# A change to a kernel

A Trainium2 kernel in Tile for eight cores. Each change is traced through the code before it is run; then its result is given, and at the end why.

## The reference

~~~python
import jax, jax.numpy as jnp
from jax import lax
import numpy as np
D_MODEL = 1024
BATCH = 1
SEQ = 1024
DEPTH = 1
GRID_W = 64
D_MIX = D_MODEL
D_CONV = D_MIX // 2
D_ATTN = D_MIX - D_CONV
HEAD_DIM = 64
N_HEADS = D_ATTN // HEAD_DIM
CONV_WIDTH = 31
NA_ROWS = 8
NA_COLS = 16
D_FF = -(-8 * D_MODEL // (3 * 256)) * 256
D_IN = 2 * D_CONV + 3 * D_ATTN
EPS = 1e-6
kernel_name = "hybrid_conformer_conv_neighbourhood_attn_block"
def rms_norm(x, g):
    xf = x.astype(jnp.float32)
    y = xf * lax.rsqrt(jnp.mean(xf * xf, axis=-1, keepdims=True) + EPS)
    return (y * g.astype(jnp.float32)).astype(x.dtype)
def layer_norm(x, g, b):
    xf = x.astype(jnp.float32)
    mu = jnp.mean(xf, axis=-1, keepdims=True)
    xc = xf - mu
    y = xc * lax.rsqrt(jnp.mean(xc * xc, axis=-1, keepdims=True) + EPS)
    return (y * g.astype(jnp.float32) + b.astype(jnp.float32)).astype(x.dtype)
def conformer_conv(a, gate, dw_kernel, dw_bias, ln_g, ln_b):
    u = a * jax.nn.sigmoid(gate)
    pad = CONV_WIDTH // 2
    y = lax.conv_general_dilated(
        u, dw_kernel[:, None, :], window_strides=(1,), padding=[(pad, pad)],
        dimension_numbers=("NWC", "WIO", "NWC"), feature_group_count=u.shape[-1])
    y = y + dw_bias
    y = layer_norm(y, ln_g, ln_b)
    return jax.nn.silu(y)
def neighbourhood_attention(q, k, v, rpb):
    B, S, H, Dh = q.shape
    rows = S // GRID_W
    kh = min(NA_ROWS, rows)
    kw = NA_COLS
    qg = q.reshape(B, rows, GRID_W, H, Dh)
    kg = k.reshape(B, rows, GRID_W, H, Dh)
    vg = v.reshape(B, rows, GRID_W, H, Dh)
    cols = jnp.arange(GRID_W)
    col_start = jnp.clip(cols - kw // 2, 0, GRID_W - kw)
    col_idx = col_start[:, None] + jnp.arange(kw)[None, :]
    col_bias_idx = col_idx - cols[:, None] + (NA_COLS - 1)
    scale = Dh ** -0.5
    def row_block(r):
        row_start = jnp.clip(r - kh // 2, 0, rows - kh)
        q_r = lax.dynamic_index_in_dim(qg, r, axis=1, keepdims=False)
        k_rows = lax.dynamic_slice_in_dim(kg, row_start, kh, axis=1)
        v_rows = lax.dynamic_slice_in_dim(vg, row_start, kh, axis=1)
        k_win = k_rows[:, :, col_idx]
        v_win = v_rows[:, :, col_idx]
        s = jnp.einsum("bqhd,brqchd->bhqrc", q_r, k_win,
                       preferred_element_type=jnp.float32) * scale
        row_bias_idx = row_start + jnp.arange(kh) - r + (NA_ROWS - 1)
        bias = rpb[:, row_bias_idx][:, :, col_bias_idx]
        s = s + jnp.transpose(bias, (0, 2, 1, 3))[None].astype(jnp.float32)
        p = jax.nn.softmax(s, axis=(-2, -1))
        return jnp.einsum("bhqrc,brqchd->bqhd", p.astype(v_win.dtype), v_win)
    out = lax.map(row_block, jnp.arange(rows))
    return jnp.moveaxis(out, 0, 1).reshape(B, S, H * Dh)
def setup_float32(seed: int = 0) -> dict:
    key = jax.random.key(0)
    ks = jax.random.split(key, 16)
    f32 = jnp.float32
    n = lambda k, shape, s: (jax.random.normal(k, shape, f32) * s).astype(f32)
    return {
        "x": n(ks[0], (BATCH, SEQ, D_MODEL), 1.0),
        "norm1_g": 1.0 + n(ks[1], (DEPTH, D_MODEL), 0.02),
        "w_in": n(ks[2], (DEPTH, D_MODEL, D_IN), D_MODEL ** -0.5),
        "q_norm_g": 1.0 + n(ks[3], (DEPTH, HEAD_DIM), 0.02),
        "k_norm_g": 1.0 + n(ks[4], (DEPTH, HEAD_DIM), 0.02),
        "rpb": n(ks[5], (DEPTH, N_HEADS, 2 * NA_ROWS - 1, 2 * NA_COLS - 1), 0.1),
        "dw_kernel": n(ks[6], (DEPTH, CONV_WIDTH, D_CONV), CONV_WIDTH ** -0.5),
        "dw_bias": n(ks[7], (DEPTH, D_CONV), 0.02),
        "conv_ln_g": 1.0 + n(ks[8], (DEPTH, D_CONV), 0.02),
        "conv_ln_b": n(ks[9], (DEPTH, D_CONV), 0.02),
        "w_out": n(ks[10], (DEPTH, D_MIX, D_MODEL), D_MIX ** -0.5),
        "norm2_g": 1.0 + n(ks[11], (DEPTH, D_MODEL), 0.02),
        "w_gate": n(ks[12], (DEPTH, D_MODEL, D_FF), D_MODEL ** -0.5),
        "w_up": n(ks[13], (DEPTH, D_MODEL, D_FF), D_MODEL ** -0.5),
        "w_down": n(ks[14], (DEPTH, D_FF, D_MODEL), D_FF ** -0.5),
    }
def reference_float32(x, norm1_g, w_in, q_norm_g, k_norm_g, rpb, dw_kernel, dw_bias,
              conv_ln_g, conv_ln_b, w_out, norm2_g, w_gate, w_up, w_down):
    B, S, _ = x.shape
    splits = [D_CONV, 2 * D_CONV, 2 * D_CONV + D_ATTN, 2 * D_CONV + 2 * D_ATTN]
    for l in range(DEPTH):
        h = rms_norm(x, norm1_g[l])
        z = h @ w_in[l]
        a, gate, q, k, v = jnp.split(z, splits, axis=-1)
        conv_out = conformer_conv(a, gate, dw_kernel[l], dw_bias[l],
                                  conv_ln_g[l], conv_ln_b[l])
        q = rms_norm(q.reshape(B, S, N_HEADS, HEAD_DIM), q_norm_g[l])
        k = rms_norm(k.reshape(B, S, N_HEADS, HEAD_DIM), k_norm_g[l])
        v = v.reshape(B, S, N_HEADS, HEAD_DIM)
        attn_out = neighbourhood_attention(q, k, v, rpb[l])
        mix = jnp.concatenate([conv_out, attn_out], axis=-1)
        x = x + mix @ w_out[l]
        h = rms_norm(x, norm2_g[l])
        x = x + (jax.nn.silu(h @ w_gate[l]) * (h @ w_up[l])) @ w_down[l]
    return x
_drawn_inputs = setup_float32
def setup_float32(seed=0):
    import zlib
    import numpy as np
    out = dict(_drawn_inputs(seed))
    spreads = {}
    factors = {'norm1_g': 5.151,
     'q_norm_g': 8.0,
     'k_norm_g': 8.0,
     'rpb': 5.783,
     'dw_bias': 11.391,
     'conv_ln_g': 19.796,
     'conv_ln_b': 19.197,
     'norm2_g': 4.093}
    for name, (base, spread) in spreads.items():
        noise = np.random.default_rng([zlib.crc32(name.encode()), seed]).standard_normal(out[name].shape)
        drawn = base * np.exp(spread * noise) if base else spread * noise
        out[name] = __import__('jax').numpy.asarray(drawn.astype(out[name].dtype))
    for name, factor in factors.items():
        out[name] = (out[name] * factor).astype(out[name].dtype)
    return out
def setup_inputs():
    return {k: jnp.asarray(v).astype(jnp.bfloat16) for k, v in setup_float32(0).items()}
def reference(**inputs):
    out = reference_float32(**{k: v.astype(jnp.float32) for k, v in inputs.items()})
    return jax.tree.map(lambda v: v.astype(jnp.bfloat16), out)
~~~

## The kernel

This version passes the check below.

~~~python
import re
import ml_dtypes
import numpy as np
import concourse.bass as bass
from concourse import mybir
from concourse.libnrt import (
    PhysicalAddress,
    get_dma_mask_from_physical,
    logical_to_physical_core_id,
)
G = [list(range(8))]
BF = mybir.dt.bfloat16
F32 = mybir.dt.float32
ACT = mybir.ActivationFunctionType
ALU = mybir.AluOpType
AX = mybir.AxisListType
POOL = mybir.EngineType.Pool
SP = mybir.EngineType.SP
AE = mybir.EngineType.Activation
EPS = 1e-6
NEG = -1e30
def input_shard_spec():
    every = ("core_a", "core_b", "hbm")
    return {
        "rpb": (None, every, None, None),
        "dw_kernel": (None, None, every),
        "dw_bias": (None, every),
        "w_gate": (None, None, "hbm"),
        "w_up": (None, None, "hbm"),
        "w_down": (None, None, "hbm"),
    }
def phys(arm, r):
    lg = arm.logical
    return logical_to_physical_core_id(lg - lg % 8 + r, arm.node_id_4 & 1, trn_type="TRN2")
def route(arm, r):
    dst = phys(arm, r)
    pa = PhysicalAddress.from_phys(dst, node_id=arm.node_id_4)
    return dict(
        pid=pa.pnc,
        routing_id=arm.pa.rid,
        dma_engine_mask=get_dma_mask_from_physical(arm.pa.phys, dst),
    )
def n_inc(arm, src, dst):
    return bin(get_dma_mask_from_physical(phys(arm, src), phys(arm, dst))).count("1")
def bc(ap, dims):
    return bass.AP(tensor=ap.tensor, offset=ap.offset, ap=[list(ap.ap[0])] + [list(d) for d in dims])
ORDER = (
    "zqk1_0:P zag0_0:P zag1_0:P zag0_1:P zag1_1:P zqk1_1:P zag0_2:P zqk1_2:P zag1_2:P zag1_3:P tg1:A "
    "zag0_3:P zqk1_3:P tg0:A U1:D qsq1:A zqk0_0:P U0:D zqk0_1:P loadL:A uc1_0:P pss1:P uc0_1:D zqk0_2:P "
    "uc0_3:P uc1_1:D uc1_2:P zqk0_3:P Ln1:A uc1_3:D zv1_0:P uc0_2:P qsq0:A zv1_1:P zv1_2:P pss0:P uc0_0:P "
    "Ex1:A cv0:P k1:D Ln0:A cv3:P Ex0:A q1:D cv1:P k0:D co3:A s7:P s5:P co0:A sb7:D zv1_3:P co1:A sb5:D "
    "cv2:P on1:A p7:A q0:D s4:P sb4:D s6:P co2:A zv0_0:P s1:P bc:P p5:A s3:P rd7:D sb1:D s2:P p4:A n7:P "
    "s0:P sb3:D zv0_1:P zv0_2:P p1:A rd5:D rd4:D zv0_3:P p3:A sb6:D pm:P rd1:D n4:P xc:D T7:P pb7:A rd3:D "
    "T4:P n5:P xq:D p6:A v7:P n3:P pb4:A sb2:D T5:P pvv:P rd6:D lnv:D on0:A T3:P n1:P sb0:D v4:P p2:A "
    "T1:P n6:D lnr:P p0:A T6:P pln:P pb5:D pb1:A rd2:D n2:P v5:P pb6:D rd0:D yc1:D v6:P n0:P v1:P pb3:A "
    "yc0:D T2:P T0:P yt1:D loadS:A pb2:D v3:P pb0:D v2:P si1:A sa1:D v0:P sa0:A xc23_0:P yt0:D xc23_1:P "
    "xc23_3:P ba:P xc23_2:P si0:A xc01_2:P xc01_0:P xc01_1:P xc01_3:P xa0:P xa1:P x2_0:D xa2:P x2_1:D "
    "tr0:P h2_0:D tr1:P xa3:P h2_1:D x2_2:D gu0:P tr2:P x2_3:D gu1:P h2_2:D tr3:P h2_3:D gu2:P gu3:P "
).split()
BANKS = (
    "zag0:1 zqk0:3 qss0:2 zv0:1 po0:1 zag1:2 zqk1:0 qss1:2 zv1:1 po1:3 s0:0 pT0:7 s1:3 pT1:1 s2:5 pT2:0 "
    "s3:4 pT3:7 s4:0 pT4:2 s5:2 pT5:4 s6:2 pT6:0 s7:0 pT7:3 pc:4 pm:4 pvv:6 pln:6 px0:7 ph0:7 px1:3 ph1:3 "
    "px2:0 ph2:0 px3:1 ph3:0 gu0:7 gu1:6 gu2:4 pw:4 pp:5 pb:6 xT0:6 xT1:7 pk:7 pR2:1 gu3:0 gu4:7 gu5:6 "
    "gu6:4 gu7:0 gu8:7 gu9:6 gu10:4 pd0:2 pd1:3 pd2:2 pd3:3 pd4:2 "
).split()
def constants():
    ident = np.eye(128, dtype=np.float32)
    p = np.arange(128)
    jbig = (p[:, None] + np.arange(248)[None, :] == 183).astype(np.float32)
    blk = (p[:, None] // 64 == p[None, :] // 64).astype(np.float32)
    i2 = (p[:, None] % 32 == np.arange(32)[None, :]).astype(np.float32)
    qr, qc = p // 8, p % 8
    st = np.clip(qr - 4, 0, 8)
    kr = np.arange(16)
    row = np.where((kr[None] >= st[:, None]) & (kr[None] < st[:, None] + 8), 0.0, NEG)
    u = np.arange(24)
    col = np.where((u[None] >= qc[:, None]) & (u[None] <= qc[:, None] + 15), 0.0, NEG)
    rest = np.concatenate([jbig, blk, i2, row, col], axis=1).astype(np.float32)
    return ident.astype(ml_dtypes.bfloat16), rest.astype(ml_dtypes.bfloat16)
def kernel(tc, ins, outs):
    nc = tc.nc
    x, w_in, out = ins["x"][0], ins["w_in"][0], outs[0][0]
    c_ident, c_rest = constants()
    d_ident = nc.inline_tensor(c_ident, name="c_ident")
    d_rest = nc.inline_tensor(c_rest, name="c_rest")
    bank_of = dict(kv.split(":") for kv in BANKS)
    with tc.sbuf_pool(name="sb", bufs=1) as sb, tc.psum_pool(name="ps", bufs=1) as ps, \
            tc.sbuf_pool(name="wk", bufs=2) as wk:
        def T(shape, dt, name):
            return sb.tile(shape, dt, name=name)
        def PS(shape, dt, name):
            return ps.tile(shape, dt, name=name, tag="b" + bank_of[name])
        ident = T([128, 128], BF, "ident")
        rest = T([128, 248 + 128 + 32 + 16 + 24], BF, "rest")
        jbig, blk1 = rest[:, 0:248], rest[:, 248:376]
        i2, rowm, colm = rest[:, 376:408], rest[:, 408:424], rest[:, 424:448]
        xown = T([128, 1024], BF, "xown")
        xt = T([128, 1024], BF, "xt")
        win = T([128, 8, 5, 64], BF, "win")
        prg = T([8, 128], BF, "prg")
        prm = T([53, 128], BF, "prm")
        prm2 = T([47, 2, 4, 32], BF, "prm2")
        f2 = T([128, 24], BF, "f2")
        wo = T([128, 8, 1024], BF, "wo")
        wg = T([128, 8, 1408], BF, "wg")
        wu = T([128, 8, 1408], BF, "wu")
        wd = T([128, 22, 512], BF, "wd")
        ho = T([128, 4, 256], BF, "ho")
        hT = [T([128, 8, 256], BF, f"hT{i}") for i in range(4)]
        mixc = T([128, 4, 128], BF, "mixc")
        mixa = T([128, 4, 128], BF, "mixa")
        x2res = T([128, 2, 512], BF, "x2res")
        h2o = T([128, 8, 128], BF, "h2o")
        h2p = T([128, 8, 128], BF, "h2p")
        rp2 = T([128, 128], F32, "rp2")
        act = T([128, 11, 256], BF, "act")
        actp = T([128, 11, 256], BF, "actp")
        fin = T([128, 8, 1024], BF, "fin")
        ACTP = [(0, 4), (4, 8), (8, 11)]
        with tc.collective(
            replica_groups=G,
            shared_outs=[hT[0][:], hT[1][:], hT[2][:], hT[3][:], mixc[:], mixa[:], x2res[:], h2p[:], rp2[:], actp[:], fin[:]],
            sems=15,
        ) as cc:
            s_c, s_a, s_h, s_x, s_r = cc.sems[0:5]
            s_act = cc.sems[5:8]
            s_f = cc.sems[8:11]
            s_z = cc.sems[11:15]
            wiv = w_in.rearrange("(k p) (g n) -> p k g n", p=128, g=5)
            def ld(o, i):
                return nc.sync.dma_start(out=o, in_=i)
            def ldw(g):
                ld(win[:, :, g, :], wiv[:, :, g, bass.ds(pid * 64, 64)])
            xv = x.rearrange("(r cb c) d -> cb r c d", r=16, cb=8)
            for arm in tc.SwitchCoreId([SP], n=128):
                ld(xt[:], xv[arm.logical % 8])
            nc.scalar.dma_start(out=ident[:], in_=d_ident[:, :])
            nc.scalar.dma_start(out=prg[:], in_=ins["norm1_g"][0].rearrange("(k p) -> k p", p=128))
            nc.scalar.preload_act_table_set("natural_log_exp_and_others")
            pid = nc.sync.partition_id()
            for g in range(4):
                ldw(g)
            par = nc.sync.snap(pid % 2)
            opar = nc.sync.snap(1 - par)
            nc.vector.memset(prm2[:], 0.0)
            nc.vector.memset(prm[:], 0.0)
            nc.vector.memset(f2[:], 0.0)
            def ldq(o, i):
                return nc.gpsimd.dma_start(out=o, in_=i)
            rp = ins["rpb"][0, 0]
            dw = ins["dw_kernel"][0]
            for g in range(2):
                ldq(prm2[8:39, g], bass.AP(tensor=dw.tensor, offset=dw.offset + 32 * g, ap=[[64, 31], [0, 4], [1, 32]]))
            ldq(rest[:], d_rest[:, :])
            ldq(f2[0:120, :], bass.AP(tensor=rp.tensor, offset=rp.offset, ap=[[31, 15], [1, 8], [1, 24]]))
            for h in range(2):
                ldq(prm[0:1, 64 * h:64 * h + 64], ins["q_norm_g" if h == 0 else "k_norm_g"][:, :])
            db = ins["dw_bias"][0]
            ld(prm[2:6, :], bass.AP(tensor=db.tensor, offset=db.offset, ap=[[16, 4], [0, 8], [1, 16]]))
            ld(prm[36:44, :], ins["norm2_g"][0].rearrange("(k p) -> k p", p=128))
            for i, nm in enumerate(("conv_ln_g", "conv_ln_b")):
                ld(prm[44 + 4 * i:48 + 4 * i, :], ins[nm][0].rearrange("(r a p) -> a r p", r=8, a=4))
            wov = ins["w_out"][0].rearrange("(h r a p) n -> h a r p n", h=2, r=8, a=4)
            def ld_wo():
                nc.gpsimd.memset(win[0:1, 0, 4, 0:2], 0.0)
                nc.gpsimd.memset(wo[0:1, :, 0:2], 0.0)
                ldw(4)
                for h in range(2):
                    for a in range(4):
                        ld(wo[:, 4 * h + a, :], wov[h, a])
                ld(xown[:], x.rearrange("(p c) d -> c p d", c=8)[bass.ds(pid, 1)].squeeze(0))
            gv = ins["w_gate"][0].rearrange("(k p) n -> p k n", p=128)
            uv = ins["w_up"][0].rearrange("(k p) n -> p k n", p=128)
            FFC = [(0, 256), (256, 640), (640, 1024), (1024, 1408)]
            def ld_ff(c):
                lo, hi = FFC[c]
                ld(wg[:, :, lo:hi], gv[:, :, lo:hi])
                ld(wu[:, :, lo:hi], uv[:, :, lo:hi])
            def ld_ff_after(c):
                lo = FFC[c][0]
                nc.gpsimd.memset(wg[0:1, 0, lo:lo + 2], 0.0)
                nc.gpsimd.memset(wu[0:1, 0, lo:lo + 2], 0.0)
                ld_ff(c)
            epsb = T([128, 1], F32, "epsb")
            nc.vector.memset(epsb[:], EPS)
            identf = T([128, 128], F32, "identf")
            mhalf = T([128, 1], F32, "mhalf")
            nc.vector.memset(mhalf[:], -0.5)
            avg = T([128, 128], BF, "avg")
            nc.vector.memset(avg[:], 1.0 / 512)
            ones_v = T([128, 8, 128], BF, "ones_v")
            nc.vector.memset(ones_v[:, :, 64:128], 1.0)
            qT = T([128, 1024], BF, "qT")
            kT = T([128, 1024], BF, "kT")
            nc.vector.memset(qT[64:128, :], 0.0)
            nc.vector.memset(kT[64:128, :], 0.0)
            U = T([128, 2, 2, 132], BF, "U")
            nc.vector.memset(U[:, :, :, 0:2], 0.0)
            nc.vector.memset(U[:, :, :, 130:132], 0.0)
            gcol = T([128, 8], F32, "gcol")
            pcol = T([128, 53], F32, "pcol")
            ssq = T([128, 2], F32, "ssq")
            rx = T([128, 1], F32, "rx")
            gq = T([128, 1], F32, "gq")
            gk = T([128, 1], F32, "gk")
            M = wd[:, 0:10, :].rearrange("p a b -> p (a b)")
            kp = T([128, 2, 44], BF, "kp")
            bedge = T([128, 3, 128], BF, "bedge")
            bint = T([128, 3, 128], BF, "bint")
            def z_mm(pz, g, h, kq):
                for kk in range(2):
                    hv = hT[kq][:, :, 128 * kk:128 * kk + 128]
                    if g == 0:
                        rhs = hv.rearrange("p b (r c) -> p r b c", r=16)[:, 8 * h:8 * h + 8]
                        dst = pz[:].rearrange("p (r b c) -> p r b c", r=8, b=8)
                    else:
                        rhs = hv[:, 4 * h:4 * h + 4]
                        dst = pz[:].rearrange("p (a b) -> p a b", a=4)
                    nc.tensor.matmul(
                        dst, lhsT=win[:, 2 * kq + kk, g:g + 2, :].rearrange("p a b -> p (a b)"), rhs=rhs,
                        start=(kq == 0 and kk == 0), stop=(kq == 3 and kk == 1))
            tile = {}
            def psum(name, shape, dt=F32):
                if name not in tile:
                    tile[name] = PS(shape, dt, name)
                return tile[name]
            srca = T([64, 8, 128], BF, "srca")
            srcc = T([128, 4, 128], BF, "srcc")
            xc = T([128, 4, 128], BF, "xc")
            xq = T([128, 4, 128], BF, "xq")
            yc = T([128, 4, 128], F32, "yc")
            cs = T([128, 4, 128], BF, "cs")
            lnv = T([128, 1], F32, "lnv")
            lnr = T([128, 1], F32, "lnr")
            x2 = T([128, 1024], BF, "x2")
            def W(shape, dt, name, tag, bufs):
                if name not in tile:
                    tile[name] = wk.tile(shape, dt, name=name, tag=tag, bufs=bufs)
                return tile[name]
            def copy(eng, dst, src):
                if eng == "A":
                    nc.scalar.activation(dst, src, ACT.Copy)
                else:
                    nc.vector.tensor_copy(out=dst, in_=src)
            def op_zag(i, e, part):
                z_mm(psum(f"zag{i}", [128, 512]), 0, i, part)
            def op_zqk(i, e, part):
                z_mm(psum(f"zqk{i}", [128, 512]), 2, i, part)
            def op_tg(i, e):
                nc.scalar.activation(W([64, 512], F32, f"tg{i}", "tg", 2)[:], tile[f"zag{i}"][64:128, :], ACT.Tanh, scale=0.5)
            def op_U(i, e):
                nc.vector.scalar_tensor_tensor(W([64, 512], BF, f"u{i}", "u", 2)[:], tile[f"tg{i}"][:], 1.0,
                                               tile[f"zag{i}"][0:64, :], ALU.add, ALU.mult)
            def op_uc(i, e, ph):
                uv = tile[f"u{i}"][:].rearrange("p (m h f) -> p f h m", h=2, f=4)
                for g in range(2):
                    (nc.gpsimd if e == "P" else nc.vector).tensor_copy(
                        out=U[32 * ph:32 * ph + 32, g, :, 2 + 64 * i:66 + 64 * i], in_=uv[32 * g:32 * g + 32, ph])
            def op_loadL(i, e):
                nc.scalar.preload_act_table_set("natural_log_exp_and_others")
            def op_loadS(i, e):
                nc.scalar.preload_act_table_set("silu_and_others")
            def op_qsq(i, e):
                nc.scalar.activation(W([128, 512], BF, f"qsq{i}", "qsq", 2)[:], tile[f"zqk{i}"][:], ACT.Square)
            def op_pss(i, e):
                nc.tensor.matmul(psum(f"qss{i}", [128, 512])[:], lhsT=blk1, rhs=tile[f"qsq{i}"][:], start=True, stop=True)
            def op_Ln(i, e):
                nc.scalar.activation(W([128, 512], F32, f"qR{i}", "f512", 2)[:], tile[f"qss{i}"][:], ACT.Ln,
                                     scale=1.0 / 64, bias=epsb[:])
            def op_Ex(i, e):
                nc.scalar.activation(tile[f"qR{i}"][:], tile[f"qR{i}"][:], ACT.Exp, scale=-0.5)
            def qk_ap(i, dst, g, lo):
                nc.vector.scalar_tensor_tensor(dst[0:64, 512 * i:512 * i + 512], tile[f"zqk{i}"][lo:lo + 64, :],
                                               g[lo:lo + 64, :], tile[f"qR{i}"][lo:lo + 64, :], ALU.mult, ALU.mult)
            def op_q(i, e):
                qk_ap(i, qT, gq, 0)
            def op_k(i, e):
                qk_ap(i, kT, gk, 64)
            def op_zv(i, e, j):
                pv = psum(f"zv{i}", [128, 4, 64])
                for k in range(8):
                    nc.tensor.matmul(pv[:, j, :], lhsT=hT[k // 2][:, 4 * i + j, 128 * (k % 2):128 * (k % 2) + 128],
                                     rhs=win[:, k, 4, :], start=(k == 0), stop=(k == 7))
            def op_on(i, e):
                copy(e, ones_v[:, 4 * i:4 * i + 4, 0:64], tile[f"zv{i}"][:])
            def op_cv(q, e):
                pc = psum("pc", [128, 4, 128])
                for d in range(10):
                    f, o = divmod(d - 4, 2)
                    nc.tensor.matmul(pc[:, q, :], lhsT=M[:, 1280 * q + 128 * d:1280 * q + 128 * d + 128],
                                     rhs=U[:, q // 2, o, 2 + f:130 + f], start=(d == 0), stop=(d == 9))
            def op_co(q, e):
                if e == "A":
                    nc.scalar.activation(srcc[:, q, :], tile["pc"][:, q, :], ACT.Identity, bias=pcol[:, 2 + q:3 + q])
                else:
                    nc.vector.tensor_scalar(srcc[:, q, :], tile["pc"][:, q, :], pcol[:, 2 + q:3 + q], None, ALU.add)
            def send(dst, src, sem, pattern, **sizes):
                inc = cc.remote_dma_broadcast_einops(dst[:], src[:], remote_sem=sem, rearrange=pattern, sizes=sizes)
                cc.wait_inc(sem, inc, acquire=[dst[:]])
            def op_bc(i, e):
                send(mixc, srcc, s_c, "R (S p) a t -> S (R p) a t", p=16)
                ld_ff_after(1)
            def op_ba(i, e):
                send(mixa, srca, s_a, "R (a p) S t -> S (R p) a t", a=4, p=16)
                ld_ff_after(2)
            def keys(j):
                lo, hi = max(j - 1, 0), min(j + 2, 8)
                return lo, hi - lo
            def op_s(j, e):
                lo, n = keys(j)
                nc.tensor.matmul(psum(f"s{j}", [128, 384])[:, 0:128 * n], lhsT=qT[:, 128 * j:128 * j + 128],
                                 rhs=kT[:, 128 * lo:128 * (lo + n)], start=True, stop=True)
            SBUFS = 3 * [("sbias", 3)] + 2 * [("tg", 2)] + 2 * [("f512", 2)] + [("sbias", 3)]
            sb_done = []
            def op_sb(j, e):
                lo, n = keys(j)
                bt = bint[:] if 0 < j < 7 else (bedge[:, 1:3] if j == 0 else bedge[:, 0:2])
                nc.vector.tensor_tensor_reduce(
                    W([128, 384], F32, f"sb{j}", *SBUFS[len(sb_done)])[:, 0:128 * n], tile[f"s{j}"][:, 0:128 * n],
                    bt.rearrange("p a b -> p (a b)"), scale=-1.0, scalar=3e38, op0=ALU.add, op1=ALU.min,
                    accum_out=W([128, 1], F32, f"nm{j}", "nm", 8)[:])
                sb_done.append(j)
            def op_p(j, e):
                n = 128 * keys(j)[1]
                nc.scalar.activation(W([128, 384], BF, f"p{j}", "p", 8)[:, 0:n], tile[f"sb{j}"][:, 0:n], ACT.Exp,
                                     bias=tile[f"nm{j}"][:], scale=-1.0, accum_out=W([128, 1], F32, f"den{j}", "den", 8)[:])
            def op_rd(j, e):
                nc.vector.reciprocal(W([128, 1], F32, f"rd{j}", "rd", 8)[:], tile[f"den{j}"][:])
            def op_n(j, e):
                pv = tile[f"p{j}"][:, 0:128 * keys(j)[1]]
                (nc.gpsimd if e == "P" else nc.vector).tensor_scalar(pv, pv, tile[f"rd{j}"][:], 1.0, ALU.mult, ALU.mult)
            def op_T(j, e):
                pt = psum(f"pT{j}", [128, 3, 128], BF)
                for b in range(keys(j)[1]):
                    nc.tensor.transpose(pt[:, b, :], tile[f"p{j}"][:, 128 * b:128 * b + 128], ident[:])
            def op_pb(j, e):
                n = keys(j)[1]
                copy(e, W([128, 3, 128], BF, f"ptb{j}", "ptb", 6)[:, 0:n], tile[f"pT{j}"][:, 0:n])
            def op_v(j, e):
                lo, n = keys(j)
                po = psum(f"po{j // 4}", [128, 4, 128])
                for b in range(n):
                    nc.tensor.matmul(po[:, j % 4, :], lhsT=ones_v[:, lo + b, :], rhs=tile[f"ptb{j}"][:, b, :],
                                     start=(b == 0), stop=(b == n - 1))
            def op_sa(i, e):
                copy(e, srca[:].rearrange("p c (r b) -> p b r c", b=8)[:, 4 * i:4 * i + 4],
                     tile[f"po{i}"][0:64].rearrange("p b (r c) -> p b r c", c=8))
            def op_pm(i, e):
                pm = psum("pm", [128, 128])
                for a in range(4):
                    nc.tensor.matmul(pm[:], lhsT=avg[:], rhs=mixc[:, a, :], start=(a == 0), stop=(a == 3))
            def op_xc(i, e):
                nc.vector.tensor_tensor(xc[:], mixc[:], bc(tile["pm"][:], [(0, 4), (1, 128)]), ALU.subtract)
            def op_xq(i, e):
                nc.vector.tensor_tensor(xq[:], xc[:], xc[:], ALU.mult)
            def op_pvv(i, e):
                pvv = psum("pvv", [128, 1])
                for a in range(4):
                    nc.tensor.matmul(pvv[:], lhsT=xq[:, a, :], rhs=avg[:, 0:1], start=(a == 0), stop=(a == 3))
            def op_lnv(i, e):
                nc.vector.tensor_scalar(lnv[:], tile["pvv"][:], EPS, None, ALU.add)
            def op_lnr(i, e):
                nc.gpsimd.tensor_tensor(lnr[:], lnv[:], mhalf[:], ALU.pow)
            def op_pln(i, e):
                nc.tensor.matmul(psum("pln", [128, 128])[:], lhsT=bc(lnr[:], [(0, 128)]), rhs=identf[:], start=True, stop=True)
            def op_yc(i, e):
                hs = slice(2 * i, 2 * i + 2)
                nc.vector.tensor_tensor(yc[:, hs], xc[:, hs], bc(tile["pln"][:], [(0, 2), (1, 128)]), ALU.mult)
            def op_yt(i, e):
                for a in range(2 * i, 2 * i + 2):
                    nc.vector.tensor_scalar(yc[:, a], yc[:, a], pcol[:, 44 + a:45 + a], pcol[:, 48 + a:49 + a],
                                            ALU.mult, ALU.add)
            def op_si(i, e):
                hs = slice(2 * i, 2 * i + 2)
                nc.scalar.activation(cs[:, hs], yc[:, hs], ACT.Silu)
            def op_xi(q, e):
                nc.tensor.matmul(psum(f"px{q}", [128, 256])[:], lhsT=ident[:], rhs=xown[:, 256 * q:256 * q + 256],
                                 start=True, stop=False)
            has_x = {q: f"xi{q}:P" in ORDER for q in range(4)}
            done_w = {q: 0 for q in range(4)}
            def wout(q, cols):
                for c in cols:
                    done_w[q] += 1
                    nc.tensor.matmul(psum(f"px{q}", [128, 256])[:], lhsT=cs[:, c, :] if c < 4 else mixa[:, c - 4, :],
                                     rhs=wo[:, c, 256 * q:256 * q + 256],
                                     start=(done_w[q] == 1 and not has_x[q]), stop=(done_w[q] == 8))
            def op_xc01_(q, e):
                wout(q, (0, 1))
            def op_xc23_(q, e):
                wout(q, (2, 3))
            def op_xa(q, e):
                wout(q, (4, 5, 6, 7))
            def op_x2_(q, e):
                cols = slice(256 * q, 256 * q + 256)
                if has_x[q]:
                    copy(e, x2[:, cols], tile[f"px{q}"][:])
                else:
                    nc.vector.tensor_tensor(x2[:, cols], tile[f"px{q}"][:], xown[:, cols], ALU.add)
            def op_tr(q, e):
                ph = psum(f"ph{q}", [128, 2, 128], BF)
                for k in range(2):
                    nc.tensor.transpose(ph[:, k, :], x2[:, 256 * q + 128 * k:256 * q + 128 * k + 128], ident[:])
            def op_h2_(q, e):
                if e == "A":
                    for k in range(2):
                        nc.scalar.activation(h2o[:, 2 * q + k, :], tile[f"ph{q}"][:, k, :], ACT.Copy,
                                             scale=pcol[:, 36 + 2 * q + k:37 + 2 * q + k])
                else:
                    nc.vector.tensor_tensor(h2o[:, 2 * q:2 * q + 2], tile[f"ph{q}"][:],
                                            bc(pcol[:, 36 + 2 * q:38 + 2 * q], [(1, 2), (0, 128)]), ALU.mult)
            gu_done = []
            def up(b, s, hh, ks=range(8), first=True, last=True):
                pgu = psum(f"gu{b}", [128, 2, 2, 128])
                whole = first and last
                for w, wt in enumerate((wg, wu)):
                    for k in ks:
                        nc.tensor.matmul(pgu[:, w, s, :], lhsT=wt[:, k, 128 * b:128 * b + 128], rhs=hh[:, k, :],
                                         start=(first and k == ks[0] and (whole or w == 0)),
                                         stop=(last and k == ks[-1] and (whole or w == 1)))
            def op_gu(q, e):
                for b in range(3):
                    up(b, 0, h2o, range(2 * q, 2 * q + 2), first=not gu_done, last=len(gu_done) == 3)
                gu_done.append(q)
            def win_scale(eng, g0, g1, k0=0, k1=8):
                for k in range(k0, k1):
                    eng.tensor_scalar(win[:, k, g0:g1], win[:, k, g0:g1], gcol[:, k:k + 1], 1.0, ALU.mult, ALU.mult)
            ENG = mybir.EngineType
            OPS = {k: v for k, v in locals().items() if k.startswith("op_")}
            with tc.manual_schedule(engines={ENG.PE, ENG.Activation, ENG.DVE, ENG.Pool, ENG.SP}):
                pw = PS([128, 128], F32, "pw")
                def warm(n):
                    for _ in range(n):
                        nc.tensor.matmul(pw[:], lhsT=avg[:], rhs=avg[:], start=True, stop=True)
                warm(22)
                pp = PS([128, 64], BF, "pp")
                xs = T([128, 1024], BF, "xs")
                nc.scalar.activation(xs[:, 0:512], xt[:, 0:512], ACT.Square, accum_out=ssq[:, 0:1])
                nc.vector.scalar_tensor_tensor(xs[:, 512:1024], xt[:, 512:1024], 1.0, xt[:, 512:1024],
                                               ALU.mult, ALU.mult, accum_out=ssq[:, 1:2])
                nc.vector.tensor_scalar(ssq[:, 1:2], ssq[:, 1:2], 1.0 / 1024, EPS, ALU.mult, ALU.add)
                nc.scalar.activation(rx[:], ssq[:, 0:1], ACT.Ln, bias=ssq[:, 1:2], scale=1.0 / 1024)
                nc.scalar.activation(rx[:], rx[:], ACT.Exp, scale=-0.5)
                nc.scalar.preload_act_table_set("exp_and_others")
                nc.tensor.transpose(pp[:, 56:64], prg[:, :], ident[0:8, 0:8])
                nc.vector.tensor_copy(out=gcol[:], in_=pp[:, 56:64])
                warm(14)
                for lo, hi in ((0, 256), (256, 512), (512, 1024)):
                    nc.vector.tensor_scalar(xs[:, lo:hi], xt[:, lo:hi], rx[:], 1.0, ALU.mult, ALU.mult)
                xT = [PS([128, 4, 128], BF, f"xT{i}") for i in range(2)]
                for k in range(8):
                    nc.tensor.transpose(xT[k // 4][:, k % 4, :], xs[:, 128 * k:128 * k + 128], ident[:])
                for i in range(4):
                    nc.vector.tensor_copy(out=ho[:, i, :], in_=xT[i // 2][:, 2 * (i % 2):2 * (i % 2) + 2].rearrange("p a b -> p (a b)"))
                    inc = cc.remote_dma_broadcast_einops(hT[i][:], ho[:, i, :], remote_sem=s_z[i], repeat="R p f -> S p R f")
                    cc.wait_inc(s_z[i], inc, acquire=[hT[i][:]])
                ld_wo()
                ld_ff(0)
                warm(8)
                pb = PS([128, 16, 24], F32, "pb")
                for kr in range(16):
                    nc.tensor.matmul(pb[:, kr, :], lhsT=jbig[:, 120 - 8 * kr:248 - 8 * kr], rhs=f2[:], start=True, stop=True)
                warm(9)
                nc.tensor.transpose(pp[:, 0:53], prm[:, :], ident[0:53, 0:53])
                pk = PS([128, 2, 48], BF, "pk")
                for g in range(2):
                    nc.tensor.transpose(pk[:, g, 0:47], prm2[:, g].rearrange("p a b -> p (a b)"), ident[0:47, 0:47])
                win_scale(nc.vector, 0, 4, 0, 4)
                nc.vector.tensor_copy(out=pcol[:], in_=pp[:, 0:53])
                for ph in range(4):
                    rows = slice(32 * ph, 32 * ph + 32)
                    nc.vector.tensor_scalar(kp[rows], pk[rows, :, ph:ph + 44], 0.5, None, ALU.mult)
                win_scale(nc.vector, 0, 4, 4, 8)
                nc.vector.tensor_scalar(gq[:], pcol[:, 0:1], 0.125, None, ALU.mult)
                nc.vector.tensor_copy(out=gk[:], in_=pcol[:, 0:1])
                warm(8)
                def tap_matrix(eng, q):
                    kv = kp[:, q // 2, 7:44]
                    eng.tensor_tensor(bc(M[:, 1280 * q:1280 * q + 1280], [(128, 10), (16, 8), (1, 16)]),
                                      bc(i2[:, 16 * (q % 2):16 * (q % 2) + 16], [(0, 10), (0, 8), (1, 16)]),
                                      bc(kv, [(4, 10), (-1, 8), (0, 16)]), ALU.mult)
                nc.gpsimd.tensor_copy(out=identf[:], in_=ident[:])
                tap_matrix(nc.gpsimd, 0)
                tap_matrix(nc.gpsimd, 1)
                nc.gpsimd.tensor_tensor(win[:, :, 4], win[:, :, 4], bc(gcol[:], [(1, 8), (0, 64)]), ALU.mult)
                for b in range(3):
                    nc.vector.tensor_tensor(
                        bedge[:, b, :].rearrange("p (r c) -> p r c", r=16),
                        pb[:, :, 8 * b:8 * b + 8], bc(rowm, [(1, 16), (0, 8)]), ALU.add)
                for b in range(3):
                    nc.vector.tensor_tensor(
                        bint[:, b, :].rearrange("p (r c) -> p r c", r=16),
                        bedge[:, b, :].rearrange("p (r c) -> p r c", r=16),
                        bc(colm[:, 8 * b:8 * b + 8], [(0, 16), (1, 8)]), ALU.add)
                tap_matrix(nc.vector, 2)
                tap_matrix(nc.vector, 3)
                for entry in ORDER:
                    m = re.fullmatch(r"([A-Za-z]+(?:2_|01_|23_)?)(\d*)(_\d)?:(.)", entry)
                    name, idx, part, eng = m.groups()
                    args = () if part is None else (int(part[1:]),)
                    OPS["op_" + name](int(idx) if idx else None, eng, *args)
                dv = ins["w_down"][0].rearrange("(h k p) n -> h p k n", h=2, p=128)
                ssq2 = T([128, 2], F32, "ssq2")
                def sq2(i):
                    sq = wk.tile([128, 512], BF, name=f"x2sq{i}", tag="qsq")
                    nc.scalar.activation(sq[:], x2[:, 512 * i:512 * i + 512], ACT.Square, accum_out=ssq2[:, i:i + 1])
                sq2(0)
                sq2(1)
                ss = T([128, 1], F32, "ss")
                nc.vector.tensor_tensor(ss[:], ssq2[:, 0:1], ssq2[:, 1:2], ALU.add)
                r2l = T([128, 1], F32, "r2l")
                nc.vector.tensor_scalar(r2l[:], ss[:], 1.0 / 1024, EPS, ALU.mult, ALU.add)
                r2 = T([128, 1], BF, "r2")
                nc.gpsimd.tensor_tensor(r2[:], r2l[:], mhalf[:], ALU.pow)
                RR = T([128, 256], F32, "RR")
                for arm in tc.SwitchCoreId([POOL], n=128):
                    me = arm.logical % 8
                    p_, o_ = me & 1, me ^ 1
                    cc.remote_dma(h2p[:], h2o[:], remote_sem=s_h, **route(arm, o_))
                    cc.remote_dma(x2res[:, 0, :], x2[:, 512 * p_:512 * p_ + 512], remote_sem=s_x, **route(arm, me))
                    cc.remote_dma(x2res[:, 1, :], x2[:, 512 - 512 * p_:1024 - 512 * p_], remote_sem=s_x, **route(arm, o_))
                cc.wait_inc(s_h, 16, acquire=[h2p[:]])
                cc.wait_inc(s_x, 32, acquire=[x2res[:]])
                pR2 = PS([128, 128], F32, "pR2")
                nc.tensor.matmul(pR2[:], lhsT=bc(r2[:], [(0, 128)]), rhs=ident[:], start=True, stop=True)
                nc.scalar.activation(RR[:, 0:128], pR2[:], ACT.Copy)
                for arm in tc.SwitchCoreId([POOL], n=128):
                    me = arm.logical % 8
                    cc.remote_dma(rp2[:], RR[:, 0:128], remote_sem=s_r, **route(arm, me ^ 1))
                cc.wait_inc(s_r, 16, acquire=[rp2[:]])
                ld_ff_after(3)
                nc.gpsimd.memset(wd[0:1, 0, 0:2], 0.0)
                nc.gpsimd.memset(wd[0:1, 11, 0:2], 0.0)
                ld(wd[:, 0:11, :], dv[bass.ds(par, 1)].squeeze(0))
                ld(wd[:, 11:22, :], dv[bass.ds(opar, 1)].squeeze(0))
                up(3, 0, h2o)
                nc.vector.tensor_copy(out=RR[:, 128:256], in_=rp2[:])
                def act_block(b):
                    gr = wk.tile([128, 256], F32, name=f"gr{b}", tag="gr")
                    nc.vector.tensor_tensor(gr[:], tile[f"gu{b}"][:, 0].rearrange("p a b -> p (a b)"), RR[:], ALU.mult)
                    nc.scalar.activation(gr[:], gr[:], ACT.Silu)
                    ur = wk.tile([128, 256], F32, name=f"ur{b}", tag="ur")
                    nc.vector.tensor_tensor(ur[:], tile[f"gu{b}"][:, 1].rearrange("p a b -> p (a b)"), RR[:], ALU.mult)
                    nc.vector.tensor_tensor(act[:, b, :], ur[:], gr[:], ALU.mult)
                for ci, (b0, b1) in enumerate(ACTP):
                    for b in range(b0, b1):
                        if f"gu{b}" not in tile:
                            up(b, 0, h2o)
                        up(b, 1, h2p)
                        act_block(b)
                    for arm in tc.SwitchCoreId([POOL], n=128):
                        me = arm.logical % 8
                        cc.remote_dma(actp[:, b0:b1, :], act[:, b0:b1, :], remote_sem=s_act[ci], **route(arm, me ^ 1))
                    cc.wait_inc(s_act[ci], 16, acquire=[actp[:, b0:b1, :]])
                res = T([128, 2, 512], BF, "res")
                ov = out.rearrange("(p j) d -> p j d", j=8)
                for f, (s, c0, c1) in enumerate(((0, 0, 512), (1, 0, 256), (1, 256, 512))):
                    pd = PS([128, c1 - c0], F32, f"pd{f}")
                    for b in range(22):
                        src = act[:, b, 128 * s:128 * s + 128] if b < 11 else actp[:, b - 11, 128 - 128 * s:256 - 128 * s]
                        nc.tensor.matmul(pd[:], lhsT=src, rhs=wd[:, b, c0:c1], start=(b == 0), stop=(b == 21))
                    nc.vector.tensor_tensor(res[:, s, c0:c1], pd[:], x2res[:, s, c0:c1], ALU.add)
                    for arm in tc.SwitchCoreId([POOL, SP], n=128):
                        me = arm.logical % 8
                        o = 512 * (me & 1)
                        if me != 0:
                            cc.remote_dma(fin[:, me ^ s, o + c0:o + c1], res[:, s, c0:c1],
                                          remote_sem=s_f[f], **route(arm, 0))
                        else:
                            nc.sync.dma_start(out=ov[:, s, c0:c1], in_=res[:, s, c0:c1])
                            view = [fin[:, r ^ s, 512 * (r & 1) + c0:512 * (r & 1) + c1] for r in range(1, 8)]
                            cc.wait_inc(s_f[f], sum(n_inc(arm, r, 0) for r in range(1, 8)), acquire=view)
                            for js, cl in ((slice(2 + s, 8, 2), 0), (slice(1 - s, 8, 2), 512)):
                                nc.sync.dma_start(out=ov[:, js, cl + c0:cl + c1], in_=fin[:, js, cl + c0:cl + c1])
~~~

## The check

Each version is built for the chip and then run in the instruction-level simulator with its race detector on. The run must end, and the outputs must be finite and agree with the reference within bounds. A version can fail by a data race, a semaphore race, a deadlock, NaN or inf, wrong values, a read of memory that it has not written, or a refusal by the build. The simulator fills memory that was never written with NaN and refuses most reads of bytes that still belong to an earlier tile. Tile gives a tile its slot at its first write; tiles of one tag take their slots in the order in which the code first writes them, while other ready work may be reordered; a deadlock over slots is found when the kernel is built.

## Change 1, to the kernel above

~~~diff
--- before.py
+++ after.py
@@ -100,6 +100,7 @@
         prg = T([8, 128], BF, "prg")
         prm = T([53, 128], BF, "prm")
         prm2 = T([47, 2, 4, 32], BF, "prm2")
+        prm4 = T([47, 4, 64], BF, "prm4")
         f2 = T([128, 24], BF, "f2")
         wo = T([128, 8, 1024], BF, "wo")
         wg = T([128, 8, 1408], BF, "wg")
@@ -136,25 +137,24 @@
                 ld(xt[:], xv[arm.logical % 8])
             nc.scalar.dma_start(out=ident[:], in_=d_ident[:, :])
             nc.scalar.dma_start(out=prg[:], in_=ins["norm1_g"][0].rearrange("(k p) -> k p", p=128))
+            dw = ins["dw_kernel"][0]
+            nc.scalar.dma_start(out=prm4[8:39], in_=bass.AP(tensor=dw.tensor, offset=dw.offset, ap=[[64, 31], [0, 4], [1, 64]]))
             nc.scalar.preload_act_table_set("natural_log_exp_and_others")
             pid = nc.sync.partition_id()
             for g in range(4):
                 ldw(g)
             par = nc.sync.snap(pid % 2)
             opar = nc.sync.snap(1 - par)
-            nc.vector.memset(prm2[:], 0.0)
+            nc.vector.memset(prm4[:], 0.0)
             nc.vector.memset(prm[:], 0.0)
             nc.vector.memset(f2[:], 0.0)
             def ldq(o, i):
                 return nc.gpsimd.dma_start(out=o, in_=i)
             rp = ins["rpb"][0, 0]
-            dw = ins["dw_kernel"][0]
-            for g in range(2):
-                ldq(prm2[8:39, g], bass.AP(tensor=dw.tensor, offset=dw.offset + 32 * g, ap=[[64, 31], [0, 4], [1, 32]]))
             ldq(rest[:], d_rest[:, :])
-            ldq(f2[0:120, :], bass.AP(tensor=rp.tensor, offset=rp.offset, ap=[[31, 15], [1, 8], [1, 24]]))
             for h in range(2):
                 ldq(prm[0:1, 64 * h:64 * h + 64], ins["q_norm_g" if h == 0 else "k_norm_g"][:, :])
+            ldq(f2[0:120, :], bass.AP(tensor=rp.tensor, offset=rp.offset, ap=[[31, 15], [1, 8], [1, 24]]))
             db = ins["dw_bias"][0]
             ld(prm[2:6, :], bass.AP(tensor=db.tensor, offset=db.offset, ap=[[16, 4], [0, 8], [1, 16]]))
             ld(prm[36:44, :], ins["norm2_g"][0].rearrange("(k p) -> k p", p=128))
@@ -443,6 +443,7 @@
                 nc.scalar.preload_act_table_set("exp_and_others")
                 nc.tensor.transpose(pp[:, 56:64], prg[:, :], ident[0:8, 0:8])
                 nc.vector.tensor_copy(out=gcol[:], in_=pp[:, 56:64])
+                nc.gpsimd.tensor_copy(out=prm2[:], in_=prm4[:].rearrange("r f (g c) -> r g f c", g=2))
                 warm(14)
                 for lo, hi in ((0, 256), (256, 512), (512, 1024)):
                     nc.vector.tensor_scalar(xs[:, lo:hi], xt[:, lo:hi], rx[:], 1.0, ALU.mult, ALU.mult)
@@ -482,6 +483,8 @@
                 tap_matrix(nc.gpsimd, 0)
                 tap_matrix(nc.gpsimd, 1)
                 nc.gpsimd.tensor_tensor(win[:, :, 4], win[:, :, 4], bc(gcol[:], [(1, 8), (0, 64)]), ALU.mult)
+                tap_matrix(nc.vector, 2)
+                tap_matrix(nc.vector, 3)
                 for b in range(3):
                     nc.vector.tensor_tensor(
                         bedge[:, b, :].rearrange("p (r c) -> p r c", r=16),
@@ -491,8 +494,6 @@
                         bint[:, b, :].rearrange("p (r c) -> p r c", r=16),
                         bedge[:, b, :].rearrange("p (r c) -> p r c", r=16),
                         bc(colm[:, 8 * b:8 * b + 8], [(0, 16), (1, 8)]), ALU.add)
-                tap_matrix(nc.vector, 2)
-                tap_matrix(nc.vector, 3)
                 for entry in ORDER:
                     m = re.fullmatch(r"([A-Za-z]+(?:2_|01_|23_)?)(\d*)(_\d)?:(.)", entry)
                     name, idx, part, eng = m.groups()
~~~

### Trace

1. The hunks in order.
 - New tile `prm4`, [47,4,64] BF, in pool `sb`.
 - On the Activation queue, a DMA of `dw_kernel` into `prm4[8:39]`; `memset(prm2)` becomes `memset(prm4)`; the two Pool-queue loads of `prm2[8:39, g]` go; the `f2` load moves behind the two `prm[0:1]` loads.
 - A Pool `tensor_copy` from `prm4` into `prm2` follows the `gcol` copy.
 - `tap_matrix(nc.vector, 2)` and `(…, 3)` move ahead of the `bedge` and `bint` loops.

2. Space. The tiles made by `T` before the scheduled block add to 170392 B per partition (150192 through `fin`, 20200 from `epsb` to `x2`). `xs`, `ssq2`, `ss`, `r2l`, `r2`, `RR` and `res` add 5138. The `wk` tags add 31840: tg 4096, u 2048, qsq 2048, f512 4096, sbias 4608, nm/den/rd 96, p 6144, ptb 4608, gr 2048, ur 2048. The sum is 207370, and rounding each slot to 32 B adds about 1046, making 208416. `prm4` is 4·64·2 = 512 B, giving 208928 against about 208 KiB. About 3,900 B remain, so it fits.

3. The new DMA's shape. The destination `prm4[8:39]` is [31,4,64]; the source is `[[64, 31], [0, 4], [1, 64]]`, so tap t goes to row 8+t, four times. Both sides are bf16, so no cast arises, and the Trainium skill's DMA page allows a repeated source; only a destination naming an element twice is unsafe. The last source element is 30·64+63 = 1983 of 31·64 = 1984. In bounds.

4. Who else writes `prm4`? Program order is now:
 `nc.scalar.dma_start(out=prm4[8:39], in_=...)`
 and, after the `ldw` loop and two snaps,
 `nc.vector.memset(prm4[:], 0.0)`.
 In the code above, `memset(prm2[:], 0.0)` came first and the `ldq` loads second. Is the new pair unordered? Both accesses go through a tile, so the write-after-write dependence is tracked: the memset waits for the DMA's completion. There is no race, but the later write wins. The memset covers all 47 rows, including 8 to 38, and no later line loads `prm4`. All of it is then 0.0.

5. The Pool copy. `prm4[:].rearrange("r f (g c) -> r g f c", g=2)` is [47,2,4,32], equal to `prm2`. Both operands are SBUF starting at partition 0, and Pool touches no PSUM. Does losing the `prm2` memset leave unwritten bytes? The copy writes every element, and the transposes `prm2[:, g]` follow it in code with a tracked dependence. It closes for initialisation, but the copied values are the zeros of step 4.

6. Following the zeros. `pk[:, g, 0:47]` is the transpose of `prm2[:, g]`, all zero. `kp[rows] = 0.5 * pk[rows, :, ph:ph + 44]` is zero for ph 0, 1, 2 and 3 alike; the largest column is 46, within the 47 written. `tap_matrix` multiplies `i2` by `kp` entries, so `M` is zero for all four q. `op_cv` then accumulates ten zero products into `pc`. `op_co` adds `pcol[:, 2 + q:3 + q]`, so `srcc` holds only `dw_bias`, loaded into `prm[2:6]` after the `prm` memset.

7. Does that become NaN? `mixc` holds the bias across 512 channels; its mean is removed, and `lnv` is a small positive variance plus EPS, so the power of -0.5 is finite. The layer norm and Silu give finite values unrelated to the input sequence. `conv_ln_g` is about 19.8, so the conv half of the mix is large and its error reaches `out` through `wo`.

8. The moved `f2` load still follows `memset(f2)`, and its reader is the `jbig` matmul. Only queue order changes; closed.

9. The moved tap matrices read `kp` and `i2`, both SBUF starting at partition 0, so the two-quadrant hazard in the skill's VectorE page does not arise. `kp` is written earlier on DVE. They write `wd[:, 0:10]`, columns 2560 to 5119 of `M`, disjoint from Pool's q 0 and 1. The `bedge` reads of `pb` come later in DVE order, but PE's next use of bank 6 (`pvv`) waits for them, and no DVE instruction ahead of them needs a later PE result. No cycle appears.

10. Ranking. One fault is found, certain on every schedule that respects the tracked order: the depthwise taps are loaded and then cleared. No race, space fault or unwritten read precedes it. The forecast is a run that ends with finite outputs whose conv branch ignores `dw_kernel`, failing the comparison with the reference.

Verdict before the run: it gives wrong values (chance of passing: 3 in 100).

### Result

The version gave wrong values.

~~~text
AssertionError: relative error 1.180088e+00 > 2e-2
assert 1.1800879097489387 < 0.02
~~~

## Trying a fix

Step 4 found it: `memset(prm4)` follows the DMA into `prm4[8:39]` and clears the taps. Steps 5 and 6 carry the zeros to `M`, so the conv branch loses `dw_kernel`; the relative error 1.180088e+00 against 2e-2 fits that loss.

~~~diff
--- before.py
+++ after.py
@@ -138,4 +138,5 @@
             nc.scalar.dma_start(out=ident[:], in_=d_ident[:, :])
             nc.scalar.dma_start(out=prg[:], in_=ins["norm1_g"][0].rearrange("(k p) -> k p", p=128))
+            nc.vector.memset(prm4[:], 0.0)
             dw = ins["dw_kernel"][0]
             nc.scalar.dma_start(out=prm4[8:39], in_=bass.AP(tensor=dw.tensor, offset=dw.offset, ap=[[64, 31], [0, 4], [1, 64]]))
@@ -146,5 +147,4 @@
             par = nc.sync.snap(pid % 2)
             opar = nc.sync.snap(1 - par)
-            nc.vector.memset(prm4[:], 0.0)
             nc.vector.memset(prm[:], 0.0)
             nc.vector.memset(f2[:], 0.0)
~~~

The memset now precedes the DMA, which waits for it by the tracked dependence, so rows 8 to 38 keep the taps and the other rows stay zero. No tile is added and space is unchanged. The new wait on the Activation queue depends only on a DVE memset without inputs, so no cycle arises. What remains is a second fault hidden in the moved tap matrices or the Pool copy, which the trace closes. Chance of passing: 93 in 100.

The patched version passed the check.

The run confirms that the taps reach the outputs within the bound once the clear precedes the load; the patched version was not run on a chip. The patch cures the fault and keeps the whole change. It only reverses the order of the two writes: before it the clear waited for the load, and now the load waits for the clear. Moving the `nc.scalar.dma_start` below the old `memset(prm4)` would also mend it.

## Why change 1 failed

The rule that decides the case is the code's own order of two writes to one tile. Tile tracks the write-after-write dependence and keeps that order, whether or not it is the one intended. In the first kernel `memset(prm2[:], 0.0)` stood before the `ldq(prm2[8:39, g], ...)` loads, and that protected the taps.

A chip would be harmed too, since the generated waits enforce the same order there (not run).

The trace in hindsight. The forecast was right, by the real cause. Step 4 decided it: "the later write wins", with no later load of `prm4`. Steps 6 and 7 hold as well: they foresaw finite but wrong output, which the assertion bears out. The patched version changed only the place of the memset and passed, so neither the moved tap matrices nor the Pool copy hid a second fault that the check could see.

To carry over. When a load is moved earlier in a kernel or given a new target tile, check that any memset which covers the loaded bytes still comes before the load in program order; dependence tracking keeps two writes in code order, including a wrong one.
